# Conformer convolution stage: taps re-divided between TensorE and VectorE, diagonals double-buffered, scratch buffers moved, and the pw1 step order changed on ScalarE and VectorE

A Trainium2 kernel in raw Bass, reviewed for correctness before it was run.

## The reference

~~~python
import jax, jax.numpy as jnp
from jax import lax
import numpy as np
D_MODEL = 1024
BATCH = 1
SEQ = 512
DEPTH = 2
N_MIXERS = 2
N_A_LAYERS = (DEPTH + 1) // 2
N_B_LAYERS = DEPTH // 2
CONV_KERNEL = 31
POOL_WINDOWS = (2, 4, 8, 16)
N_POOL_GROUPS = len(POOL_WINDOWS)
POOL_GROUP_DIM = D_MODEL // N_POOL_GROUPS
D_FF = ((8 * D_MODEL // 3 + 127) // 128) * 128
FFN_CONV_KERNEL = 3
RMS_EPS = 1e-6
LN_EPS = 1e-5
kernel_name = "hybrid_conformerconv_msnpool_convffn"
def rmsnorm(x, g):
    xf = x.astype(jnp.float32)
    y = xf * lax.rsqrt(jnp.mean(xf * xf, axis=-1, keepdims=True) + RMS_EPS)
    return (y * g.astype(jnp.float32)).astype(x.dtype)
def layernorm(x, g, b):
    xf = x.astype(jnp.float32)
    mu = jnp.mean(xf, axis=-1, keepdims=True)
    var = jnp.mean(jnp.square(xf - mu), axis=-1, keepdims=True)
    y = (xf - mu) * lax.rsqrt(var + LN_EPS)
    return (y * g.astype(jnp.float32) + b.astype(jnp.float32)).astype(x.dtype)
def causal_dwconv(x, w, b):
    k, c = w.shape
    y = lax.conv_general_dilated(
        x, w[:, None, :].astype(x.dtype),
        window_strides=(1,), padding=((k - 1, 0),),
        dimension_numbers=("NWC", "WIO", "NWC"),
        feature_group_count=c)
    return y + b
def conformer_conv_module(h, w_pw1, b_pw1, w_dw, b_dw, ln_g, ln_b, w_pw2, b_pw2):
    d = h.shape[-1]
    a = jnp.einsum("bsd,de->bse", h, w_pw1) + b_pw1
    u = a[..., :d] * jax.nn.sigmoid(a[..., d:])
    u = causal_dwconv(u, w_dw, b_dw)
    u = jax.nn.silu(layernorm(u, ln_g, ln_b))
    return jnp.einsum("bsd,de->bse", u, w_pw2) + b_pw2
def multiscale_pool_mixer(h, w_grp, b_grp, scale):
    bsz, s, d = h.shape
    hf = h.astype(jnp.float32)
    cs = jnp.concatenate(
        [jnp.zeros((bsz, 1, d), jnp.float32), lax.cumsum(hf, axis=1)], axis=1)
    t = jnp.arange(s)
    outs = []
    for g, w in enumerate(POOL_WINDOWS):
        sl = slice(g * POOL_GROUP_DIM, (g + 1) * POOL_GROUP_DIM)
        c = cs[..., sl]
        lagged = jnp.pad(c[:, : s + 1 - w], ((0, 0), (w - 1, 0), (0, 0)))
        win_sum = c[:, 1:] - lagged
        cnt = jnp.minimum(t + 1, w).astype(jnp.float32)[None, :, None]
        outs.append(win_sum / cnt - hf[..., sl])
    pooled = jnp.stack(outs, axis=2).astype(h.dtype)
    mixed = jnp.einsum("bsgc,gce->bsge", pooled, w_grp).reshape(bsz, s, d)
    return scale * (mixed + b_grp)
def conv_ffn(h, w_up, w_dw, b_dw, w_down):
    up = jnp.einsum("bsd,df->bsf", h, w_up)
    act, gate = up[..., :D_FF], up[..., D_FF:]
    act = causal_dwconv(act, w_dw, b_dw)
    return jnp.einsum("bsf,fd->bsd", jax.nn.silu(act) * gate, w_down)
def setup_inputs(seed: int = 0) -> dict:
    key = jax.random.key(seed)
    ks = jax.random.split(key, 24)
    f32 = jnp.float32
    D, G, Cg = D_MODEL, N_POOL_GROUPS, POOL_GROUP_DIM
    nrm = lambda k, shape, sc: jax.random.normal(k, shape, f32) * sc
    gain = lambda k, shape: 1.0 + 0.05 * jax.random.normal(k, shape, f32)
    return {
        "x": jax.random.normal(ks[0], (BATCH, SEQ, D), f32),
        "norm_mix": gain(ks[1], (DEPTH, D)),
        "norm_ffn": gain(ks[2], (DEPTH, D)),
        "conv_w_pw1": nrm(ks[3], (N_A_LAYERS, D, 2 * D), D ** -0.5),
        "conv_b_pw1": nrm(ks[4], (N_A_LAYERS, 2 * D), 0.02),
        "conv_w_dw": nrm(ks[5], (N_A_LAYERS, CONV_KERNEL, D), CONV_KERNEL ** -0.5),
        "conv_b_dw": nrm(ks[6], (N_A_LAYERS, D), 0.02),
        "conv_ln_g": gain(ks[7], (N_A_LAYERS, D)),
        "conv_ln_b": nrm(ks[8], (N_A_LAYERS, D), 0.02),
        "conv_w_pw2": nrm(ks[9], (N_A_LAYERS, D, D), D ** -0.5),
        "conv_b_pw2": nrm(ks[10], (N_A_LAYERS, D), 0.02),
        "pool_w": nrm(ks[11], (N_B_LAYERS, G, Cg, Cg), Cg ** -0.5),
        "pool_b": nrm(ks[12], (N_B_LAYERS, D), 0.02),
        "pool_scale": gain(ks[13], (N_B_LAYERS, D)),
        "ffn_w_up": nrm(ks[14], (DEPTH, D, 2 * D_FF), D ** -0.5),
        "ffn_w_dw": nrm(ks[15], (DEPTH, FFN_CONV_KERNEL, D_FF), FFN_CONV_KERNEL ** -0.5),
        "ffn_b_dw": nrm(ks[16], (DEPTH, D_FF), 0.02),
        "ffn_w_down": nrm(ks[17], (DEPTH, D_FF, D), D_FF ** -0.5),
        "final_norm": gain(ks[18], (D,)),
    }
def reference(x, norm_mix, norm_ffn, conv_w_pw1, conv_b_pw1, conv_w_dw, conv_b_dw,
              conv_ln_g, conv_ln_b, conv_w_pw2, conv_b_pw2, pool_w, pool_b, pool_scale,
              ffn_w_up, ffn_w_dw, ffn_b_dw, ffn_w_down, final_norm):
    ia, ib = 0, 0
    for i in range(DEPTH):
        h = rmsnorm(x, norm_mix[i])
        if i % N_MIXERS == 0:
            x = x + conformer_conv_module(
                h, conv_w_pw1[ia], conv_b_pw1[ia], conv_w_dw[ia], conv_b_dw[ia],
                conv_ln_g[ia], conv_ln_b[ia], conv_w_pw2[ia], conv_b_pw2[ia])
            ia += 1
        else:
            x = x + multiscale_pool_mixer(h, pool_w[ib], pool_b[ib], pool_scale[ib])
            ib += 1
        h = rmsnorm(x, norm_ffn[i])
        x = x + conv_ffn(h, ffn_w_up[i], ffn_w_dw[i], ffn_b_dw[i], ffn_w_down[i])
    return rmsnorm(x, final_norm)
_drawn_inputs = setup_inputs
def setup_inputs(seed=0):
    import zlib
    import numpy as np
    out = dict(_drawn_inputs(seed))
    spreads = {}
    factors = {'conv_b_pw1': 4.253,
     'conv_ln_b': 5.035,
     'conv_b_pw2': 3.193,
     'pool_b': 4.289,
     'ffn_b_dw': 4.644}
    for name, (base, spread) in spreads.items():
        noise = np.random.default_rng([zlib.crc32(name.encode()), seed]).standard_normal(out[name].shape)
        drawn = base * np.exp(spread * noise) if base else spread * noise
        out[name] = __import__('jax').numpy.asarray(drawn.astype(out[name].dtype))
    for name, factor in factors.items():
        out[name] = (out[name] * factor).astype(out[name].dtype)
    return out
~~~

## The kernel before

This version passed the check below.

~~~python
import concourse.bass as bass
from concourse import mybir
from contextlib import ExitStack
P = 128
D = 1024
T = 512
FF = 2816
KD = D // P
KF = FF // P
UNIT = 8 * 2 * P
DOWN_K = KF // 2
DOWN_UNIT = DOWN_K * P
POOL_UNIT = 2 * 2 * 2 * P
TAPS = 31
PAD = TAPS - 1
WINDOWS = (2, 4, 8, 16)
RMS_EPS = 1e-6
LN_EPS = 1e-5
DEPTH = 2
PW1_STEPS = 4
PW2_STEPS = 2
UP_STEPS = KF // 2
DOWN_STEPS = KD
M_PW1 = 0
M_PW2 = M_PW1 + PW1_STEPS
M_UP = [M_PW2 + PW2_STEPS, 0]
M_DOWN = [M_UP[0] + UP_STEPS, 0]
M_POOL = M_DOWN[0] + DOWN_STEPS
M_UP[1] = M_POOL + 1
M_DOWN[1] = M_UP[1] + UP_STEPS
DRAINED_PW1, DRAINED_UP, DRAINED_POOL = 0, (PW1_STEPS, PW1_STEPS + UP_STEPS + 2), PW1_STEPS + UP_STEPS
X_PW2, X_DOWN, X_POOL = 0, (KD, 3 * KD), 2 * KD
H_IN, H_PW2, H_POOL = 0, KD, 2 * KD
Q_IN, Q_PW2, Q_DOWN, Q_POOL = 0, KD, (2 * KD, 4 * KD), 3 * KD
S_IN, S_PW2, S_DOWN, S_POOL = 0, KD + 1, (2 * (KD + 1), 4 * (KD + 1)), 3 * (KD + 1)
COL = {}
_at = 0
for _name, _n in [("mix0", KD), ("mix1", KD), ("ffn0", KD), ("ffn1", KD), ("final", KD), ("b_pw1", 2 * KD),
                  ("b_dw", KD), ("ln_g", KD), ("ln_b", KD), ("b_pw2", KD), ("pool_b", KD), ("pool_s", KD),
                  ("w_dw", KD * TAPS), ("ffn_dw", DEPTH * KF * 4)]:
    COL[_name] = _at
    _at += _n
N_COLS = _at
PE_TAPS = [12, 12, 12, 15]
MAX_PE_TAPS = max(PE_TAPS)
BANK_SUM, BANK_CONV, BANK_MEAN = 4, 5, 7
def build(nc, x_in, vecs, ident_in, w_pw1, w_pw2, w_up, w_down, w_pool, out):
    f32, f32r = mybir.dt.float32, mybir.dt.float32r
    ALU, ACT = mybir.AluOpType, mybir.ActivationFunctionType
    MUL, ADD, SUB = ALU.mult, ALU.add, ALU.subtract
    ctx = ExitStack()
    with ctx:
        at = [nc.sbuf_base]
        def place(name, shape, dt, offset=None):
            size = 4
            for n in shape[1:]:
                size *= n
            size = (size + 31) // 32 * 32
            if offset is None:
                offset = at[0]
                at[0] += size
            return nc.alloc_sbuf_tensor_at(name, shape, dt, offset=offset)
        at[0] = (at[0] + 31) // 32 * 32
        par = place("par", [P, N_COLS], f32)
        ident = place("ident", [P, P], f32)
        ones = place("ones", [P, P], f32)
        eps = place("eps", [P, 2], f32)
        inv_count = place("inv_count", [P, 16], f32)
        x_res = place("x_res", [P, KD, T], f32)
        h_hi = place("h_hi", [P, KD, T], f32r)
        h_lo = place("h_lo", [P, KD, T], f32r)
        w_raw = [place(f"w_raw{s}", [P, UNIT], f32) for s in range(2)]
        w_hi = [place(f"w_hi{s}", [P, UNIT], f32r) for s in range(2)]
        w_lo = [place(f"w_lo{s}", [P, UNIT], f32r) for s in range(2)]
        rms = place("rms", [P, T], f32)
        sumsq = place("sumsq", [P, T], f32)
        sq = place("sq", [P, 2, T], f32)
        act_in = place("act_in", [P, 2, 2 + T], f32)
        y = place("y", [P, 2, T], f32)
        U_HI = at[0]
        u_hi = place("u_hi", [P, KF, T], f32r)
        U_LO = at[0]
        u_lo = place("u_lo", [P, KF, T], f32r)
        v_hi, v_lo = u_lo[:, 0:KD, :], u_lo[:, KD:2 * KD, :]
        conv_out = place("conv_out", [P, KD, T], f32, U_HI)
        o = U_HI + KD * T * 4
        glu = place("glu", [P, 2, PAD + T], f32, o)
        glu_hi = place("glu_hi", [P, 2, PAD + T], f32r, o + 4352)
        glu_lo = place("glu_lo", [P, 2, PAD + T], f32r, o + 2 * 4352)
        tap_sum = place("tap_sum", [P, 2, T], f32, o + 3 * 4352)
        val = place("val", [P, 2, T], f32, o + 3 * 4352 + 4096)
        gate = place("gate", [P, 2, T], f32, o + 3 * 4352 + 2 * 4096)
        tap_hi = place("tap_hi", [P, KD * TAPS], f32r, U_LO)
        tap_lo = place("tap_lo", [P, KD * TAPS], f32r, U_LO + 1024)
        diag_hi = [place(f"diag_hi{t}", [P, MAX_PE_TAPS, P], f32r, U_LO + 2048 + t * MAX_PE_TAPS * 512) for t in range(2)]
        diag_lo = [place(f"diag_lo{t}", [P, MAX_PE_TAPS, P], f32r, U_LO + 2048 + (2 + t) * MAX_PE_TAPS * 512) for t in range(2)]
        mean = place("mean", [P, T], f32, o)
        rstd = place("rstd", [P, T], f32, o + 2048)
        pool_h = place("pool_h", [P, 2, 16 + T], f32, U_HI)
        win_a = place("win_a", [P, 2, 16 + T], f32, U_HI + 4224)
        win_b = place("win_b", [P, 2, 16 + T], f32, U_HI + 2 * 4224)
        pooled = place("pooled", [P, 2, T], f32, U_HI + 3 * 4224)
        out_sb = place("out_sb", [P, KD, T], f32, U_HI)
        bank = [ctx.enter_context(nc.psum_tensor(f"bank{b}", [P, T], f32)) for b in range(8)]
        def sem(name):
            return ctx.enter_context(nc.semaphore(name))
        def sems(name, n=2):
            return [sem(f"{name}{i}") for i in range(n)]
        par_loaded, ident_loaded, out_stored = sem("par_loaded"), sem("ident_loaded"), sem("out_stored")
        x_loaded = sems("x_loaded", 4)
        raw_loaded = sems("raw_loaded")
        w_rounded = sems("w_rounded")
        w_split = sems("w_split")
        unit_done = sems("unit_done")
        drained = sems("drained", 4)
        x_updated, h_rounded, h_split = sem("x_updated"), sem("h_rounded"), sem("h_split")
        squared, summed = sem("squared"), sem("summed")
        stat_mm, root_done, rms_ready = sem("stat_mm"), sem("root_done"), sem("rms_ready")
        consts_set, memory_cleared = sem("consts_set"), sem("memory_cleared")
        taps_split, tap_rounded = sem("taps_split"), sem("tap_rounded")
        diag_ready = sems("diag_ready")
        gate_ready, glu_done = sems("gate_ready"), sems("glu_done")
        glu_rounded, glu_split = sems("glu_rounded"), sems("glu_split")
        tap_step = sems("tap_step")
        conv_mm, conv_drained = sems("conv_mm"), sem("conv_drained")
        mean_mm, mean_ready, centred = sem("mean_mm"), sem("mean_ready"), sem("centred")
        dev_squared, dev_summed = sem("dev_squared"), sem("dev_summed")
        std_ready, rstd_ready = sem("std_ready"), sem("rstd_ready")
        normed, swished, v_rounded, v_split = sem("normed"), sem("swished"), sem("v_rounded"), sem("v_split")
        tap2_done, tap1_done, conv3_done = sems("tap2_done"), sems("tap1_done"), sems("conv3_done")
        silu_done, act_scaled = sems("silu_done"), sems("act_scaled")
        u_rounded, u_split = sems("u_rounded"), sems("u_split")
        pool_step, pooled_done = sem("pool_step"), sem("pooled_done")
        out_ready = sem("out_ready")
        def col(name, i, n=1):
            return par[:, bass.ds(COL[name] + i, n)]
        def flat(ap):
            return ap.rearrange("p a t -> p (a t)")
        def chunk(tensor, c):
            return flat(tensor[:, bass.ds(c, 1), :])
        def as_f32(ap):
            return ap.bitcast(f32)
        block = ctx.enter_context(nc.Block())
        @block.sync
        def _(sp):
            sp.dma_start(par[:, :], vecs).then_inc(par_loaded, 16)
            sp.dma_start(x_res[:, 0:2, :], x_in[:, 0:2, :]).then_inc(x_loaded[0], 16)
            def load_step(source, first, m, columns, wait=True):
                for s in range(2):
                    if wait:
                        sp.wait_ge(w_split[s], m)
                    sp.dma_start(w_raw[s][:, 0:columns], source[first + s]).then_inc(raw_loaded[s], 16)
            load_step(w_pw1, 0, M_PW1, UNIT, wait=False)
            for q in range(1, 4):
                sp.dma_start(x_res[:, 2 * q:2 * q + 2, :], x_in[:, 2 * q:2 * q + 2, :]).then_inc(x_loaded[q], 16)
            sp.dma_start(ident[:, :], ident_in).then_inc(ident_loaded, 16)
            with sp.Fori(1, PW1_STEPS) as i:
                load_step(w_pw1, 2 * i, M_PW1 + i, UNIT)
            with sp.Fori(0, PW2_STEPS) as i:
                load_step(w_pw2, 2 * i, M_PW2 + i, UNIT)
            for layer in range(DEPTH):
                if layer == 1:
                    load_step(w_pool, 0, M_POOL, POOL_UNIT)
                with sp.Fori(0, UP_STEPS) as i:
                    load_step(w_up, 2 * i + 2 * UP_STEPS * layer, M_UP[layer] + i, UNIT)
                with sp.Fori(0, DOWN_STEPS) as e:
                    load_step(w_down, 2 * e + 2 * DOWN_STEPS * layer, M_DOWN[layer] + e, DOWN_UNIT)
            for c in range(KD):
                sp.wait_ge(out_ready, c + 1)
                sp.dma_start(out[:, c, :], out_sb[:, c, :]).then_inc(out_stored, 16)
            sp.wait_ge(out_stored, 16 * KD)
        @block.gpsimd
        def _(pool):
            nc.gpsimd.memset(ones[:, :], 1.0).then_inc(consts_set, 1)
            nc.gpsimd.memset(eps[:, 0:1], RMS_EPS).then_inc(consts_set, 1)
            nc.gpsimd.memset(eps[:, 1:2], LN_EPS).then_inc(consts_set, 1)
            nc.gpsimd.memset(act_in[:, :, 0:2], 0.0).then_inc(consts_set, 1)
            nc.gpsimd.memset(glu[:, :, 0:PAD], 0.0).then_inc(consts_set, 1)
            for t in range(max(WINDOWS) - 1):
                nc.gpsimd.memset(inv_count[:, t:t + 1], 1.0 / (t + 1)).then_inc(consts_set, 1)
        CONSTS = 5 + max(WINDOWS) - 1
        @block.scalar
        def _(act):
            def round_unit(s, m, columns, first=False):
                act.wait_ge(raw_loaded[s], 16 * (m + 1))
                if not first:
                    act.wait_ge(unit_done[s], m)
                nc.scalar.activation(w_hi[s][:, 0:columns], w_raw[s][:, 0:columns], ACT.Copy).then_inc(w_rounded[s], 1)
            def round_x(c, norm, s_index, t):
                if norm is not None:
                    nc.scalar.activation(chunk(h_hi, c), chunk(x_res, c), ACT.Copy, scale=col(norm, c)).then_inc(h_rounded, 1)
                act.wait_ge(summed, s_index)
                nc.scalar.activation(sq[:, t, :], chunk(x_res, c), ACT.Square).then_inc(squared, 1)
            def root(n):
                act.wait_ge(stat_mm, n + 1)
                nc.scalar.activation(rms[:, :], bank[BANK_SUM][:, :], ACT.Sqrt, scale=1.0 / D, bias=eps[:, 0:1]).then_inc(root_done, 1)
            act.wait_ge(par_loaded, 16)
            act.wait_ge(consts_set, CONSTS)
            for c in range(KD):
                act.wait_ge(x_loaded[c // 2], 16)
                round_x(c, "mix0", S_IN + max(c, 1), c % 2)
                if c == 1:
                    for s in range(2):
                        round_unit(s, M_PW1, UNIT, first=True)
                if c == 5:
                    nc.scalar.activation(tap_hi[:, :], par[:, COL["w_dw"]:COL["w_dw"] + KD * TAPS], ACT.Copy).then_inc(tap_rounded, 1)
            root(0)
            def diagonals(i, t):
                if i == 0 and t == 0:
                    act.wait_ge(ident_loaded, 16)
                    act.wait_ge(taps_split, 1)
                if i:
                    act.wait_ge(conv_mm[t], i)
                for k in range(PE_TAPS[i]):
                    w = (2 * i + t) * TAPS + k
                    nc.scalar.activation(diag_hi[t][:, k, :], ident[:, :], ACT.Copy, scale=as_f32(tap_hi[:, w:w + 1])).then_inc(diag_ready[t], 1)
                    nc.scalar.activation(diag_lo[t][:, k, :], ident[:, :], ACT.Copy, scale=as_f32(tap_lo[:, w:w + 1])).then_inc(diag_ready[t], 1)
            diagonals(0, 0)
            for i in range(PW1_STEPS):
                round_unit(0, M_PW1 + i + 1, UNIT)
                for t in range(2):
                    act.wait_ge(drained[2 + t], DRAINED_PW1 + i + 1)
                    nc.scalar.activation(gate[:, t, :], gate[:, t, :], ACT.Sigmoid, bias=col("b_pw1", KD + 2 * i + t)).then_inc(gate_ready[t], 1)
                for t in range(2):
                    act.wait_ge(glu_done[t], i + 1)
                    if i:
                        act.wait_ge(conv_mm[t], i)
                    nc.scalar.activation(glu_hi[:, t, :], glu[:, t, :], ACT.Copy).then_inc(glu_rounded[t], 1)
                round_unit(1, M_PW1 + i + 1, UNIT)
                if i == 0:
                    diagonals(0, 1)
                else:
                    diagonals(i, 0)
                    diagonals(i, 1)
            act.wait_ge(mean_mm, 1)
            nc.scalar.activation(mean[:, :], bank[BANK_MEAN][:, :], ACT.Copy, scale=1.0 / D).then_inc(mean_ready, 1)
            for c in range(KD):
                act.wait_ge(centred, c + 1)
                if c >= 2:
                    act.wait_ge(dev_summed, c - 1)
                nc.scalar.activation(sq[:, c % 2, :], conv_out[:, c, :], ACT.Square).then_inc(dev_squared, 1)
            act.wait_ge(dev_summed, KD)
            nc.scalar.activation(rstd[:, :], bank[BANK_SUM][:, :], ACT.Sqrt, scale=1.0 / D, bias=eps[:, 1:2]).then_inc(std_ready, 1)
            for c in range(KD):
                act.wait_ge(normed, c + 1)
                nc.scalar.activation(conv_out[:, c, :], conv_out[:, c, :], ACT.Silu, scale=col("ln_g", c), bias=col("ln_b", c)).then_inc(swished, 1)
                act.wait_ge(swished, c + 1)
                nc.scalar.activation(v_hi[:, c, :], conv_out[:, c, :], ACT.Copy).then_inc(v_rounded, 1)
            def pw2_step(j, next_m):
                for s in range(2):
                    for t in range(2):
                        c = 4 * j + 2 * s + t
                        act.wait_ge(x_updated, X_PW2 + c + 1)
                        round_x(c, "ffn0", S_PW2 + c, t)
                    round_unit(s, next_m, UNIT)
            for j in range(PW2_STEPS):
                pw2_step(j, M_PW2 + j + 1)
            def up_step(layer, i, columns):
                m, f = M_UP[layer], DRAINED_UP[layer]
                n = layer * UP_STEPS
                for t in range(2):
                    act.wait_ge(drained[t], f + i + 1)
                    w = COL["ffn_dw"] + 4 * (layer * KF + t) + 8 * i
                    nc.scalar.activation(y[:, t, :], act_in[:, t, 2:2 + T], ACT.Identity,
                                         scale=par[:, bass.ds(w + 2, 1)], bias=par[:, bass.ds(w + 3, 1)]).then_inc(tap2_done[t], 1)
                round_unit(0, m + i + 1, columns)
                for t in range(2):
                    act.wait_ge(conv3_done[t], n + i + 1)
                    nc.scalar.activation(y[:, t, :], y[:, t, :], ACT.Silu).then_inc(silu_done[t], 1)
                for t in range(2):
                    act.wait_ge(drained[2 + t], f + i + 1)
                    nc.scalar.activation(chunk(u_hi, 2 * i + t), y[:, t, :], ACT.Copy).then_inc(u_rounded[t], 1)
                round_unit(1, m + i + 1, columns)
            def down_step(layer, j, columns):
                m = M_DOWN[layer]
                for t in range(2):
                    round_unit(0, m + 2 * j + t + 1, columns[t])
                    act.wait_ge(x_updated, X_DOWN[layer] + 2 * j + t + 1)
                    round_x(2 * j + t, None, S_DOWN[layer] + 2 * j + t, t)
                    round_unit(1, m + 2 * j + t + 1, columns[t])
            for layer in range(DEPTH):
                if layer == 1:
                    root(2)
                    for c in range(KD):
                        act.wait_ge(pooled_done, c + 1)
                        nc.scalar.activation(v_hi[:, c, :], pooled[:, c % 2, :], ACT.Copy).then_inc(v_rounded, 1)
                    for s in range(2):
                        for e in range(4 * s, 4 * s + 4):
                            act.wait_ge(x_updated, X_POOL + e + 1)
                            round_x(e, "ffn1", S_POOL + e, e % 2)
                        round_unit(s, M_UP[1], UNIT)
                root(1 if layer == 0 else 3)
                with act.Fori(0, UP_STEPS - 1) as i:
                    up_step(layer, i, UNIT)
                up_step(layer, UP_STEPS - 1, DOWN_UNIT)
                with act.Fori(0, DOWN_STEPS // 2 - 1) as j:
                    down_step(layer, j, (DOWN_UNIT, DOWN_UNIT))
                j = DOWN_STEPS // 2 - 1
                if layer == 0:
                    down_step(layer, j, (DOWN_UNIT, POOL_UNIT))
                else:
                    m = M_DOWN[1] + 2 * j + 1
                    for t in range(2):
                        if t == 0:
                            round_unit(0, m, DOWN_UNIT)
                        act.wait_ge(x_updated, X_DOWN[1] + 2 * j + t + 1)
                        round_x(2 * j + t, None, S_DOWN[1] + 2 * j + t, t)
                        if t == 0:
                            round_unit(1, m, DOWN_UNIT)
            root(4)
        @block.vector
        def _(dve):
            V = nc.vector
            def split_unit(s, m, columns):
                dve.wait_ge(w_rounded[s], m + 1)
                V.tensor_tensor(w_lo[s][:, 0:columns], w_raw[s][:, 0:columns], as_f32(w_hi[s][:, 0:columns]), SUB).then_inc(w_split[s], 1)
            def clear_sums():
                V.memset(sumsq[:, :], 0.0).then_inc(summed, 1)
            def split_x(c, norm, h_index, q_index, s_index, t):
                if norm is not None:
                    dve.wait_ge(h_rounded, h_index + 1)
                    V.scalar_tensor_tensor(chunk(h_lo, c), chunk(x_res, c), col(norm, c), as_f32(chunk(h_hi, c)), MUL, SUB).then_inc(h_split, 1)
                dve.wait_ge(squared, q_index + 1)
                dve.wait_ge(summed, s_index + 1)
                V.tensor_tensor(sumsq[:, :], sumsq[:, :], sq[:, t, :], ADD).then_inc(summed, 1)
            def inverse(n):
                dve.wait_ge(root_done, n + 1)
                V.reciprocal(rms[:, :], rms[:, :]).then_inc(rms_ready, 1)
                dve.wait_ge(rms_ready, n + 1)
            clear_sums()
            dve.wait_ge(par_loaded, 16)
            for c in range(KD):
                dve.wait_ge(x_loaded[c // 2], 16)
                split_x(c, "mix0", H_IN + c, Q_IN + c, S_IN + c, c % 2)
                if c == 1:
                    for s in range(2):
                        split_unit(s, M_PW1, UNIT)
                if c == 5:
                    dve.wait_ge(tap_rounded, 1)
                    V.tensor_tensor(tap_lo[:, :], par[:, COL["w_dw"]:COL["w_dw"] + KD * TAPS], as_f32(tap_hi[:, :]), SUB).then_inc(taps_split, 1)
            inverse(0)
            dve.wait_ge(consts_set, CONSTS)
            steps_before = [sum(TAPS - n for n in PE_TAPS[:i]) for i in range(PW1_STEPS)]
            def taps(i):
                for k in range(PE_TAPS[i], TAPS):
                    for t in range(2):
                        c = 2 * i + t
                        src, w = glu[:, t, k:k + T], col("w_dw", c * TAPS + k)
                        if k == PE_TAPS[i]:
                            V.tensor_scalar(tap_sum[:, t, :], src, w, col("b_dw", c), MUL, ADD).then_inc(tap_step[t], 1)
                        else:
                            dve.wait_ge(tap_step[t], steps_before[i] + k - PE_TAPS[i])
                            V.scalar_tensor_tensor(tap_sum[:, t, :], src, w, tap_sum[:, t, :], MUL, ADD).then_inc(tap_step[t], 1)
            def conv_sum(i):
                for t in range(2):
                    dve.wait_ge(tap_step[t], steps_before[i] + TAPS - PE_TAPS[i])
                    dve.wait_ge(conv_mm[t], i + 1)
                    V.tensor_tensor(conv_out[:, 2 * i + t, :], bank[BANK_CONV + t][:, :], tap_sum[:, t, :], ADD).then_inc(conv_drained, 1)
            for i in range(PW1_STEPS):
                for t in range(2):
                    dve.wait_ge(unit_done[0], M_PW1 + i + 1)
                    V.tensor_tensor(val[:, t, :], bank[t][:, :], rms[:, :], MUL).then_inc(drained[t], 1)
                split_unit(0, M_PW1 + i + 1, UNIT)
                if i:
                    taps(i - 1)
                for t in range(2):
                    dve.wait_ge(unit_done[1], M_PW1 + i + 1)
                    V.tensor_tensor(gate[:, t, :], bank[2 + t][:, :], rms[:, :], MUL).then_inc(drained[2 + t], 1)
                if i:
                    conv_sum(i - 1)
                for t in range(2):
                    dve.wait_ge(gate_ready[t], i + 1)
                    dve.wait_ge(drained[t], DRAINED_PW1 + i + 1)
                    V.scalar_tensor_tensor(glu[:, t, PAD:PAD + T], val[:, t, :], col("b_pw1", 2 * i + t), gate[:, t, :], ADD, MUL).then_inc(glu_done[t], 1)
                for t in range(2):
                    dve.wait_ge(glu_rounded[t], i + 1)
                    V.tensor_tensor(glu_lo[:, t, :], glu[:, t, :], as_f32(glu_hi[:, t, :]), SUB).then_inc(glu_split[t], 1)
                split_unit(1, M_PW1 + i + 1, UNIT)
            taps(PW1_STEPS - 1)
            conv_sum(PW1_STEPS - 1)
            dve.wait_ge(mean_ready, 1)
            for c in range(KD):
                V.tensor_tensor(conv_out[:, c, :], conv_out[:, c, :], mean[:, :], SUB).then_inc(centred, 1)
            clear_sums()
            dve.wait_ge(std_ready, 1)
            V.reciprocal(rstd[:, :], rstd[:, :]).then_inc(rstd_ready, 1)
            dve.wait_ge(rstd_ready, 1)
            def split_v(c):
                dve.wait_ge(v_rounded, c + 1)
                V.tensor_tensor(v_lo[:, c, :], conv_out[:, c, :], as_f32(v_hi[:, c, :]), SUB).then_inc(v_split, 1)
            for c in range(KD):
                V.tensor_tensor(conv_out[:, c, :], conv_out[:, c, :], rstd[:, :], MUL).then_inc(normed, 1)
                if c >= 2:
                    split_v(c - 2)
            split_v(KD - 2)
            split_v(KD - 1)
            for j in range(PW2_STEPS):
                for s in range(2):
                    for t in range(2):
                        c = 4 * j + 2 * s + t
                        dve.wait_ge(unit_done[s], M_PW2 + j + 1)
                        V.scalar_tensor_tensor(x_res[:, c, :], bank[2 * s + t][:, :], col("b_pw2", c), x_res[:, c, :], ADD, ADD).then_inc(x_updated, 1)
                    for t in range(2):
                        c = 4 * j + 2 * s + t
                        split_x(c, "ffn0", H_PW2 + c, Q_PW2 + c, S_PW2 + c, t)
                    split_unit(s, M_PW2 + j + 1, UNIT)
            def up_step(layer, i, columns):
                m = M_UP[layer]
                n = layer * UP_STEPS
                w = [COL["ffn_dw"] + 4 * (layer * KF + t) + 8 * i for t in range(2)]
                for t in range(2):
                    dve.wait_ge(unit_done[0], m + i + 1)
                    V.tensor_tensor(act_in[:, t, 2:2 + T], bank[t][:, :], rms[:, :], MUL).then_inc(drained[t], 1)
                split_unit(0, m + i + 1, columns)
                for t in range(2):
                    dve.wait_ge(tap2_done[t], n + i + 1)
                    V.scalar_tensor_tensor(y[:, t, :], act_in[:, t, 1:1 + T], par[:, bass.ds(w[t] + 1, 1)], y[:, t, :], MUL, ADD).then_inc(tap1_done[t], 1)
                for t in range(2):
                    dve.wait_ge(tap1_done[t], n + i + 1)
                    V.scalar_tensor_tensor(y[:, t, :], act_in[:, t, 0:T], par[:, bass.ds(w[t], 1)], y[:, t, :], MUL, ADD).then_inc(conv3_done[t], 1)
                for t in range(2):
                    dve.wait_ge(silu_done[t], n + i + 1)
                    V.tensor_tensor(y[:, t, :], y[:, t, :], rms[:, :], MUL).then_inc(act_scaled[t], 1)
                for t in range(2):
                    dve.wait_ge(act_scaled[t], n + i + 1)
                    dve.wait_ge(unit_done[1], m + i + 1)
                    V.tensor_tensor(y[:, t, :], bank[2 + t][:, :], y[:, t, :], MUL).then_inc(drained[2 + t], 1)
                for t in range(2):
                    dve.wait_ge(u_rounded[t], n + i + 1)
                    V.tensor_tensor(chunk(u_lo, 2 * i + t), y[:, t, :], as_f32(chunk(u_hi, 2 * i + t)), SUB).then_inc(u_split[t], 1)
                split_unit(1, m + i + 1, columns)
            def down_step(layer, j, columns):
                m = M_DOWN[layer]
                for t in range(2):
                    e = 2 * j + t
                    if columns[t]:
                        split_unit(0, m + e + 1, columns[t])
                    dve.wait_ge(unit_done[1], m + e + 1)
                    V.tensor_tensor(chunk(x_res, e), bank[t][:, :], chunk(x_res, e), ADD).then_inc(x_updated, 1)
                    split_x(e, None, None, Q_DOWN[layer] + e, S_DOWN[layer] + e, t)
                    if columns[t]:
                        split_unit(1, m + e + 1, columns[t])
            def split_pooled(c):
                dve.wait_ge(v_rounded, KD + c + 1)
                V.tensor_tensor(v_lo[:, c, :], pooled[:, c % 2, :], as_f32(v_hi[:, c, :]), SUB).then_inc(v_split, 1)
            for layer in range(DEPTH):
                if layer == 1:
                    inverse(2)
                    for buffer in (pool_h, win_a, win_b):
                        V.memset(buffer[:, :, 0:16], 0.0).then_inc(pool_step, 1)
                    steps = 3
                    for c in range(KD):
                        group, t = c // 2, c % 2
                        w = WINDOWS[group]
                        V.scalar_tensor_tensor(pool_h[:, t, 16:], x_res[:, c, :], col("mix1", c), rms[:, :], MUL, MUL).then_inc(pool_step, 1)
                        steps += 1
                        dve.wait_ge(pool_step, steps)
                        src, reach, dst = pool_h, 1, win_a
                        while reach < w:
                            V.tensor_tensor(dst[:, t, 16:], src[:, t, 16:], src[:, t, 16 - reach:16 - reach + T], ADD).then_inc(pool_step, 1)
                            steps += 1
                            dve.wait_ge(pool_step, steps)
                            src, dst = dst, (win_b if dst is win_a else win_a)
                            reach *= 2
                        V.tensor_tensor(dst[:, t, 16:16 + w - 1], src[:, t, 16:16 + w - 1], inv_count[:, 0:w - 1], MUL).then_inc(pool_step, 1)
                        steps += 1
                        dve.wait_ge(pool_step, steps)
                        if c >= 2:
                            dve.wait_ge(v_rounded, KD + c - 1)
                        V.tensor_tensor(pooled[:, t, 0:w - 1], dst[:, t, 16:16 + w - 1], pool_h[:, t, 16:16 + w - 1], SUB).then_inc(pool_step, 1)
                        V.scalar_tensor_tensor(pooled[:, t, w - 1:T], src[:, t, 16 + w - 1:16 + T], 1.0 / w, pool_h[:, t, 16 + w - 1:16 + T], MUL, SUB).then_inc(pooled_done, 1)
                        steps += 1
                        if c >= 1:
                            split_pooled(c - 1)
                    split_pooled(KD - 1)
                    clear_sums()
                    dve.wait_ge(v_split, 2 * KD)
                    for s in range(2):
                        for b in range(4):
                            e = 4 * s + b
                            dve.wait_ge(unit_done[s], M_POOL + 1)
                            V.tensor_scalar(pooled[:, b % 2, :], bank[b][:, :], col("pool_b", e), col("pool_s", e), ADD, MUL).then_inc(drained[b], 1)
                            dve.wait_ge(drained[b], DRAINED_POOL + s + 1)
                            V.tensor_tensor(x_res[:, e, :], pooled[:, b % 2, :], x_res[:, e, :], ADD).then_inc(x_updated, 1)
                            if b % 2:
                                for c in (e - 1, e):
                                    split_x(c, "ffn1", H_POOL + c, Q_POOL + c, S_POOL + c, c % 2)
                        split_unit(s, M_UP[1], UNIT)
                inverse(1 if layer == 0 else 3)
                with dve.Fori(0, UP_STEPS - 1) as i:
                    up_step(layer, i, UNIT)
                up_step(layer, UP_STEPS - 1, DOWN_UNIT)
                clear_sums()
                with dve.Fori(0, DOWN_STEPS // 2 - 1) as j:
                    down_step(layer, j, (DOWN_UNIT, DOWN_UNIT))
                down_step(layer, DOWN_STEPS // 2 - 1, (DOWN_UNIT, POOL_UNIT if layer == 0 else 0))
            inverse(4)
            for c in range(KD):
                V.scalar_tensor_tensor(out_sb[:, c, :], x_res[:, c, :], col("final", c), rms[:, :], MUL, MUL).then_inc(out_ready, 1)
        @block.tensor
        def _(pe):
            M = nc.tensor
            def three_passes(dst, s, w_at, hi, lo, start, stop):
                a, b = w_hi[s][:, w_at:w_at + P], w_lo[s][:, w_at:w_at + P]
                M.matmul(dst, a, hi, start=start, stop=False)
                M.matmul(dst, a, lo, start=False, stop=False)
                return M.matmul(dst, b, hi, start=False, stop=stop)
            def unit(s, m, hi, lo, before=None):
                pe.wait_ge(w_split[s], m + 1)
                for k in range(KD):
                    if before:
                        before(k)
                    for t in range(2):
                        last = three_passes(bank[2 * s + t][:, :], s, (2 * k + t) * P, hi[:, k, :], lo[:, k, :], k == 0, k == KD - 1)
                last.then_inc(unit_done[s], 1)
            def wait_drained(banks, count):
                for b in banks:
                    pe.wait_ge(drained[b], count)
            def sum_channels(n):
                pe.wait_ge(summed, (KD + 1) * (n + 1))
                M.matmul(bank[BANK_SUM][:, :], ones[:, :], sumsq[:, :], start=True, stop=True).then_inc(stat_mm, 1)
            def h_chunks(first):
                def before(k):
                    if k == 0 or k >= 6:
                        pe.wait_ge(h_split, first + max(k + 1, 6))
                return before
            def v_chunks(first):
                def before(k):
                    pe.wait_ge(v_split, first + k + 1)
                return before
            def tensor_taps(i):
                n = PE_TAPS[i]
                for t in range(2):
                    pe.wait_ge(diag_ready[t], 2 * sum(PE_TAPS[:i + 1]))
                    pe.wait_ge(glu_split[t], i + 1)
                    if i:
                        pe.wait_ge(conv_drained, 2 * (i - 1) + t + 1)
                    for k in range(n):
                        hi, lo = glu_hi[:, t, k:k + T], glu_lo[:, t, k:k + T]
                        dst = bank[BANK_CONV + t][:, :]
                        M.matmul(dst, diag_hi[t][:, k, :], hi, start=k == 0, stop=False)
                        M.matmul(dst, diag_hi[t][:, k, :], lo, start=False, stop=False)
                        last = M.matmul(dst, diag_lo[t][:, k, :], hi, start=False, stop=k == n - 1)
                    last.then_inc(conv_mm[t], 1)
            def sum_for_mean(i):
                for c in (2 * i, 2 * i + 1):
                    pe.wait_ge(conv_drained, c + 1)
                    last = M.matmul(bank[BANK_MEAN][:, :], ones[:, :], conv_out[:, c, :], start=c == 0, stop=c == KD - 1)
                if i == PW1_STEPS - 1:
                    last.then_inc(mean_mm, 1)
            pe.wait_ge(consts_set, CONSTS)
            for i in range(PW1_STEPS):
                for s in range(2):
                    if i:
                        wait_drained((2 * s, 2 * s + 1), DRAINED_PW1 + i)
                    unit(s, M_PW1 + i, h_hi, h_lo, (lambda k: pe.wait_ge(h_split, H_IN + k + 1)) if i == 0 and s == 0 else None)
                    if i == 0 and s == 0:
                        sum_channels(0)
                if i >= 2:
                    sum_for_mean(i - 2)
                if i:
                    tensor_taps(i - 1)
            sum_for_mean(PW1_STEPS - 2)
            tensor_taps(PW1_STEPS - 1)
            sum_for_mean(PW1_STEPS - 1)
            for c in range(KD):
                pe.wait_ge(dev_squared, c + 1)
                M.matmul(bank[BANK_SUM][:, :], ones[:, :], sq[:, c % 2, :], start=c == 0, stop=c == KD - 1).then_inc(dev_summed, 1)
            for j in range(PW2_STEPS):
                for s in range(2):
                    if j:
                        pe.wait_ge(x_updated, X_PW2 + 4 * (j - 1) + 2 * s + 2)
                    unit(s, M_PW2 + j, v_hi, v_lo, v_chunks(0) if j == 0 and s == 0 else None)
            def up_step(layer, i, norm=None):
                h = h_chunks(H_PW2 if layer == 0 else H_POOL)
                for s in range(2):
                    wait_drained((2 * s, 2 * s + 1), DRAINED_UP[layer] + i)
                    unit(s, M_UP[layer] + i, h_hi, h_lo, h)
                    if s == 0 and norm is not None:
                        sum_channels(norm)
            def down_step(layer, j):
                for t in range(2):
                    e = 2 * j + t
                    pe.wait_ge(drained[t], DRAINED_UP[layer] + UP_STEPS)
                    pe.wait_ge(x_updated, X_DOWN[layer] + e - 1)
                    for s in range(2):
                        pe.wait_ge(w_split[s], M_DOWN[layer] + e + 1)
                        for b in range(2):
                            pe.wait_ge(u_split[b], UP_STEPS * layer + ((DOWN_K + 1) // 2 if s == 0 else UP_STEPS))
                        for k in range(DOWN_K):
                            kk = s * DOWN_K + k
                            last = three_passes(bank[t][:, :], s, k * P, u_hi[:, kk, :], u_lo[:, kk, :], kk == 0, kk == KF - 1)
                        last.then_inc(unit_done[s], 1)
            for layer in range(DEPTH):
                if layer == 1:
                    sum_channels(2)
                    for s in range(2):
                        pe.wait_ge(w_split[s], M_POOL + 1)
                        for b in range(4):
                            if s:
                                wait_drained((b,), DRAINED_POOL + s)
                            group = 2 * s + b // 2
                            pe.wait_ge(v_split, KD + 2 * group + 2)
                            for k in range(2):
                                c = 2 * group + k
                                last = three_passes(bank[b][:, :], s, ((b // 2) * 2 + k) * 2 * P + (b % 2) * P, v_hi[:, c, :], v_lo[:, c, :], k == 0, k == 1)
                        last.then_inc(unit_done[s], 1)
                up_step(layer, 0, norm=1 if layer == 0 else 3)
                with pe.Fori(1, UP_STEPS) as i:
                    up_step(layer, i)
                with pe.Fori(0, DOWN_STEPS // 2) as j:
                    down_step(layer, j)
            sum_channels(4)
def _columns(v):
    return v.reshape(-1, P).T
def kernel(**inputs):
    import numpy as np
    import concourse.bacc as bacc
    from concourse.bass_utils import run_bass_kernel_spmd
    a = {k: np.asarray(v) for k, v in inputs.items()}
    w_dw = a["conv_w_dw"][0].reshape(TAPS, KD, P).transpose(2, 1, 0).reshape(P, KD * TAPS)
    ffn_dw = np.concatenate([a["ffn_w_dw"], a["ffn_b_dw"][:, None, :]], axis=1)
    ffn_dw = ffn_dw.reshape(DEPTH, 4, KF, P).transpose(3, 0, 2, 1).reshape(P, DEPTH * KF * 4)
    vecs = np.concatenate(
        [_columns(v) for v in (a["norm_mix"][0], a["norm_mix"][1], a["norm_ffn"][0], a["norm_ffn"][1], a["final_norm"],
                               a["conv_b_pw1"][0], a["conv_b_dw"][0], a["conv_ln_g"][0], a["conv_ln_b"][0],
                               a["conv_b_pw2"][0], a["pool_b"][0], a["pool_scale"][0])] + [w_dw, ffn_dw], axis=1)
    pw1 = a["conv_w_pw1"][0].reshape(KD, P, 2, PW1_STEPS, 2 * P).transpose(3, 2, 1, 0, 4).reshape(2 * PW1_STEPS, P, UNIT)
    pw2 = a["conv_w_pw2"][0].reshape(KD, P, 2 * PW2_STEPS, 2 * P).transpose(2, 1, 0, 3).reshape(2 * PW2_STEPS, P, UNIT)
    up = a["ffn_w_up"].reshape(DEPTH, KD, P, 2, UP_STEPS, 2 * P).transpose(0, 4, 3, 2, 1, 5).reshape(DEPTH * 2 * UP_STEPS, P, UNIT)
    down = a["ffn_w_down"].reshape(DEPTH, 2, DOWN_K, P, DOWN_STEPS, P).transpose(0, 4, 1, 3, 2, 5).reshape(DEPTH * 2 * DOWN_STEPS, P, DOWN_UNIT)
    pool = a["pool_w"][0].reshape(2, 2, 2, P, 2 * P).transpose(0, 3, 1, 2, 4).reshape(2, P, POOL_UNIT)
    arrays = {
        "x": a["x"][0].reshape(T, KD, P).transpose(2, 1, 0),
        "vecs": vecs,
        "ident": np.eye(P, dtype=np.float32),
        "w_pw1": pw1, "w_pw2": pw2, "w_up": up, "w_down": down, "w_pool": pool,
    }
    arrays = {k: np.ascontiguousarray(v) for k, v in arrays.items()}
    nc = bacc.Bacc("TRN2", target_bir_lowering=False, num_devices=1)
    args = [nc.dram_tensor(k, v.shape, mybir.dt.float32, kind="ExternalInput").ap() for k, v in arrays.items()]
    out = nc.dram_tensor("out", (P, KD, T), mybir.dt.float32, kind="ExternalOutput").ap()
    build(nc, *args, out)
    r = run_bass_kernel_spmd(nc, [arrays], core_ids=[0])
    return np.ascontiguousarray(r.results[0]["out"].transpose(2, 1, 0).reshape(1, T, D))
~~~

## The change

The change shortens the pw1 and depthwise-convolution phase by taking work off its critical path. ScalarE builds the diagonal tap matrices one step ahead into two sets chosen by `i % 2`, and room for the second set comes from letting `val` and `gate` borrow `y` and `act_in`, which are idle until the FFN. VectorE's taps are cut at `EARLY_TAPS`, so the gate drain and the second weight split run between the halves and TensorE gets its next unit sooner. The tap division becomes 11, 12, 12, 14.

~~~diff
--- before.py
+++ after.py
@@ -40,10 +40,11 @@
                   ("w_dw", KD * TAPS), ("ffn_dw", DEPTH * KF * 4)]:
     COL[_name] = _at
     _at += _n
 N_COLS = _at
-PE_TAPS = [12, 12, 12, 15]
-MAX_PE_TAPS = max(PE_TAPS)
+PE_TAPS = [11, 12, 12, 14]
+DIAG_TAPS = [max(PE_TAPS[0::2]), max(PE_TAPS[1::2])]
+EARLY_TAPS = 18
 BANK_SUM, BANK_CONV, BANK_MEAN = 4, 5, 7
 def build(nc, x_in, vecs, ident_in, w_pw1, w_pw2, w_up, w_down, w_pool, out):
     f32, f32r = mybir.dt.float32, mybir.dt.float32r
     ALU, ACT = mybir.AluOpType, mybir.ActivationFunctionType
@@ -87,14 +88,18 @@
         glu = place("glu", [P, 2, PAD + T], f32, o)
         glu_hi = place("glu_hi", [P, 2, PAD + T], f32r, o + 4352)
         glu_lo = place("glu_lo", [P, 2, PAD + T], f32r, o + 2 * 4352)
         tap_sum = place("tap_sum", [P, 2, T], f32, o + 3 * 4352)
-        val = place("val", [P, 2, T], f32, o + 3 * 4352 + 4096)
-        gate = place("gate", [P, 2, T], f32, o + 3 * 4352 + 2 * 4096)
-        tap_hi = place("tap_hi", [P, KD * TAPS], f32r, U_LO)
-        tap_lo = place("tap_lo", [P, KD * TAPS], f32r, U_LO + 1024)
-        diag_hi = [place(f"diag_hi{t}", [P, MAX_PE_TAPS, P], f32r, U_LO + 2048 + t * MAX_PE_TAPS * 512) for t in range(2)]
-        diag_lo = [place(f"diag_lo{t}", [P, MAX_PE_TAPS, P], f32r, U_LO + 2048 + (2 + t) * MAX_PE_TAPS * 512) for t in range(2)]
+        val, gate = y, act_in[:, :, 2:2 + T]
+        o_taps = o + 3 * 4352 + 4096
+        tap_hi = place("tap_hi", [P, KD * TAPS], f32r, o_taps)
+        tap_lo = place("tap_lo", [P, KD * TAPS], f32r, o_taps + 1024)
+        o_diag = [o_taps + 2048, o_taps + 2048 + 4 * DIAG_TAPS[0] * P * 4]
+        diag_hi = [[place(f"diag_hi{q}{t}", [P, DIAG_TAPS[q], P], f32r, o_diag[q] + t * DIAG_TAPS[q] * P * 4)
+                    for t in range(2)] for q in range(2)]
+        diag_lo = [[place(f"diag_lo{q}{t}", [P, DIAG_TAPS[q], P], f32r, o_diag[q] + (2 + t) * DIAG_TAPS[q] * P * 4)
+                    for t in range(2)] for q in range(2)]
+        assert o_diag[1] + 4 * DIAG_TAPS[1] * P * 4 <= U_HI + 2 * KF * T * 4
         mean = place("mean", [P, T], f32, o)
         rstd = place("rstd", [P, T], f32, o + 2048)
         pool_h = place("pool_h", [P, 2, 16 + T], f32, U_HI)
         win_a = place("win_a", [P, 2, 16 + T], f32, U_HI + 4224)
@@ -208,31 +213,30 @@
             def diagonals(i, t):
                 if i == 0 and t == 0:
                     act.wait_ge(ident_loaded, 16)
                     act.wait_ge(taps_split, 1)
-                if i:
-                    act.wait_ge(conv_mm[t], i)
+                if i >= 2:
+                    act.wait_ge(conv_mm[t], i - 1)
                 for k in range(PE_TAPS[i]):
                     w = (2 * i + t) * TAPS + k
-                    nc.scalar.activation(diag_hi[t][:, k, :], ident[:, :], ACT.Copy, scale=as_f32(tap_hi[:, w:w + 1])).then_inc(diag_ready[t], 1)
-                    nc.scalar.activation(diag_lo[t][:, k, :], ident[:, :], ACT.Copy, scale=as_f32(tap_lo[:, w:w + 1])).then_inc(diag_ready[t], 1)
+                    nc.scalar.activation(diag_hi[i % 2][t][:, k, :], ident[:, :], ACT.Copy, scale=as_f32(tap_hi[:, w:w + 1])).then_inc(diag_ready[t], 1)
+                    nc.scalar.activation(diag_lo[i % 2][t][:, k, :], ident[:, :], ACT.Copy, scale=as_f32(tap_lo[:, w:w + 1])).then_inc(diag_ready[t], 1)
             diagonals(0, 0)
+            diagonals(0, 1)
             for i in range(PW1_STEPS):
                 round_unit(0, M_PW1 + i + 1, UNIT)
                 for t in range(2):
                     act.wait_ge(drained[2 + t], DRAINED_PW1 + i + 1)
                     nc.scalar.activation(gate[:, t, :], gate[:, t, :], ACT.Sigmoid, bias=col("b_pw1", KD + 2 * i + t)).then_inc(gate_ready[t], 1)
+                round_unit(1, M_PW1 + i + 1, UNIT)
                 for t in range(2):
                     act.wait_ge(glu_done[t], i + 1)
                     if i:
                         act.wait_ge(conv_mm[t], i)
                     nc.scalar.activation(glu_hi[:, t, :], glu[:, t, :], ACT.Copy).then_inc(glu_rounded[t], 1)
-                round_unit(1, M_PW1 + i + 1, UNIT)
-                if i == 0:
-                    diagonals(0, 1)
-                else:
-                    diagonals(i, 0)
-                    diagonals(i, 1)
+                if i < PW1_STEPS - 1:
+                    diagonals(i + 1, 0)
+                    diagonals(i + 1, 1)
             act.wait_ge(mean_mm, 1)
             nc.scalar.activation(mean[:, :], bank[BANK_MEAN][:, :], ACT.Copy, scale=1.0 / D).then_inc(mean_ready, 1)
             for c in range(KD):
                 act.wait_ge(centred, c + 1)
@@ -340,10 +344,10 @@
                     V.tensor_tensor(tap_lo[:, :], par[:, COL["w_dw"]:COL["w_dw"] + KD * TAPS], as_f32(tap_hi[:, :]), SUB).then_inc(taps_split, 1)
             inverse(0)
             dve.wait_ge(consts_set, CONSTS)
             steps_before = [sum(TAPS - n for n in PE_TAPS[:i]) for i in range(PW1_STEPS)]
-            def taps(i):
-                for k in range(PE_TAPS[i], TAPS):
+            def taps(i, first=0, last=TAPS):
+                for k in range(max(first, PE_TAPS[i]), last):
                     for t in range(2):
                         c = 2 * i + t
                         src, w = glu[:, t, k:k + T], col("w_dw", c * TAPS + k)
                         if k == PE_TAPS[i]:
@@ -361,22 +365,23 @@
                     dve.wait_ge(unit_done[0], M_PW1 + i + 1)
                     V.tensor_tensor(val[:, t, :], bank[t][:, :], rms[:, :], MUL).then_inc(drained[t], 1)
                 split_unit(0, M_PW1 + i + 1, UNIT)
                 if i:
-                    taps(i - 1)
+                    taps(i - 1, last=EARLY_TAPS)
                 for t in range(2):
                     dve.wait_ge(unit_done[1], M_PW1 + i + 1)
                     V.tensor_tensor(gate[:, t, :], bank[2 + t][:, :], rms[:, :], MUL).then_inc(drained[2 + t], 1)
+                split_unit(1, M_PW1 + i + 1, UNIT)
                 if i:
+                    taps(i - 1, first=EARLY_TAPS)
                     conv_sum(i - 1)
                 for t in range(2):
                     dve.wait_ge(gate_ready[t], i + 1)
                     dve.wait_ge(drained[t], DRAINED_PW1 + i + 1)
                     V.scalar_tensor_tensor(glu[:, t, PAD:PAD + T], val[:, t, :], col("b_pw1", 2 * i + t), gate[:, t, :], ADD, MUL).then_inc(glu_done[t], 1)
                 for t in range(2):
                     dve.wait_ge(glu_rounded[t], i + 1)
                     V.tensor_tensor(glu_lo[:, t, :], glu[:, t, :], as_f32(glu_hi[:, t, :]), SUB).then_inc(glu_split[t], 1)
-                split_unit(1, M_PW1 + i + 1, UNIT)
             taps(PW1_STEPS - 1)
             conv_sum(PW1_STEPS - 1)
             dve.wait_ge(mean_ready, 1)
             for c in range(KD):
@@ -537,11 +542,11 @@
                         pe.wait_ge(conv_drained, 2 * (i - 1) + t + 1)
                     for k in range(n):
                         hi, lo = glu_hi[:, t, k:k + T], glu_lo[:, t, k:k + T]
                         dst = bank[BANK_CONV + t][:, :]
-                        M.matmul(dst, diag_hi[t][:, k, :], hi, start=k == 0, stop=False)
-                        M.matmul(dst, diag_hi[t][:, k, :], lo, start=False, stop=False)
-                        last = M.matmul(dst, diag_lo[t][:, k, :], hi, start=False, stop=k == n - 1)
+                        M.matmul(dst, diag_hi[i % 2][t][:, k, :], hi, start=k == 0, stop=False)
+                        M.matmul(dst, diag_hi[i % 2][t][:, k, :], lo, start=False, stop=False)
+                        last = M.matmul(dst, diag_lo[i % 2][t][:, k, :], hi, start=False, stop=k == n - 1)
                     last.then_inc(conv_mm[t], 1)
             def sum_for_mean(i):
                 for c in (2 * i, 2 * i + 1):
                     pe.wait_ge(conv_drained, c + 1)
~~~

## The check

The check is the build for the chip, then a run in the instruction-level simulator with its race detector on. The run must end, and the outputs must be finite and agree with the reference within bounds. The ways it can end:

A. it passes
B. a data race: two accesses to the same memory (SBUF, PSUM or DRAM) that nothing orders, a PSUM bank conflict among them
C. a semaphore race: a wait that different increments can meet, or an increment or clear that is not ordered with a wait and can change what the wait sees
D. deadlock or hang: instructions wait on each other for ever, whether the build finds the cycle, the simulator stops, or the run times out
E. NaN or inf turns up in an output or on the way
F. wrong values: finite, but they differ from the reference by more than the check allows
G. a read of memory that was never written or still holds another tile's data, or an access out of bounds
H. the build refuses the kernel: no space, an operand or instruction that the hardware rules do not allow, or a check of the builder such as low-precision accumulation
I. the chip stops the program with an error

## The review, before the run

**Placement.** With offsets from U_HI, `conv_out` ends at 16384, which is `o`.
- `tap_sum` ends at o+17152 = 33536, which is `o_taps`. `tap_hi` and `tap_lo` fill 33536 to 35584.
- `DIAG_TAPS` is [12, 14]. Set 0 spans 35584 to 60160 and set 1 spans 60160 to 88832.
- The limit in the assert is 90112, so it holds. Set 0 serves steps 0 and 2 (11 and 12 taps), and set 1 serves steps 1 and 3 (12 and 14), so no index overruns.

**Diagonals against later tenants.** `v_hi` (45056 to 61440) and `v_lo` (61440 to 77824) lie over both sets. The last diagonal read is in `tensor_taps(3)`. It raises `conv_mm`, which `conv_sum(3)` waits for; then come `conv_drained`, the mean matmul and `act.wait_ge(mean_mm, 1)`. ScalarE and VectorE both write v after that chain. `u_hi` and `u_lo` are written later still.

**Diagonal reuse.** `diagonals(i, t)` waits for `conv_mm[t]` at `i - 1` when `i >= 2`. Step 2 overwrites step 0's set after count 1, and step 3 overwrites step 1's after count 2. Steps 0 and 1 write fresh memory. PE waits for `diag_ready` at 22, 46, 70 and 98, and ScalarE raises it in that order.

**`val = y`.** VectorE writes it, waits on `drained[t]`, and reads it in the GLU. ScalarE first writes `y` in the FFN. By then it has waited on `glu_done` 4 and on a later `drained[t]`, so the last GLU read is behind it.

**`gate = act_in[:, :, 2:2 + T]`.** The order is VectorE write, `drained[2+t]`, ScalarE sigmoid in place, `gate_ready`, VectorE read. The two zero columns lie outside the view, and both engines wait on `consts_set`. The FFN's write to `act_in` is on VectorE, after it waits for `glu_rounded`, which follows the last GLU read. Slicing an AP by an integer is already done with `v_hi`.

**Split taps.** VectorE counts per step are 20, 19, 19 and 17, so `steps_before` is 0, 20, 39, 58. For step 0 the early half covers k = 11..17, giving 7 increments. The late half starts with a wait for 0 + 18 - 11 = 7. The initialising `tensor_scalar` stays in the early half because every `PE_TAPS` value is below 18. `glu` is overwritten only after the late half and `conv_sum(i - 1)`.

**Deadlock, the place of least trust.** VectorE now blocks in `split_unit(1, i + 1)` before the late taps.
- That needs ScalarE's `round_unit(1, i + 1)`, which follows the sigmoids. Those need `drained[2+t]`, raised just before the split.
- Its other needs are `unit_done[1]` at i+1, already seen by VectorE, and a load that SP issues after the previous split.
- ScalarE reaches that point after `diagonals(i)`, which needs `conv_mm` at i-1. VectorE's `conv_sum(i - 2)` needed the same count one trip earlier.
- `glu_hi` needs `glu_done` i+1 and `conv_mm` i. PE's `tensor_taps(i - 1)` needs `glu_split` i, `diag_ready` and `conv_drained`, all from the previous trip.
- The last trip rounds and splits unit 4, which is pw2's first, and SP loads it.

No cycle appears in trips 0 to 3 or in the tail.

**Moved weight split.** `w_hi[1]` is rewritten after `unit_done[1]`. VectorE's read of the old value is covered by `w_split[1]`, the SP load and `raw_loaded[1]`. `w_lo[1]` is written after `w_rounded[1]`, which implies the PE unit is finished.

**`glu_hi`, `glu_lo`, PSUM.** `glu_hi` waits on `conv_mm`, and `glu_lo` follows `conv_sum(i - 1)`, which waits on it too. Banks 5 and 6 keep their `conv_drained` waits. The Trainium skill's PSUM page has the first matmul of a group clear the written-bits; `start=k == 0` still does that for each group.

**Semaphores, build, numerics.** Each touched compute semaphore has one incrementing engine. The new tensor names are distinct and offsets stay multiples of 32. Every tap 0..30 is still applied once, with the same three-pass split on PE, so values move only by rounding.

Chances: A 93%, B 2.5%, C 0.5%, D 1.5%, E 0.3%, F 0.8%, G 0.4%, H 0.9%, I 0.1%.

Forecast: A

## The result

The version passed the check.

## Why

The pass settles that the build, the race detector and the value comparison found nothing wrong. The reasons below come from reading the code. No run with a part left out is shown, so every "would have" here is not run.

**Order of the second weight split.** This is the riskiest place.
- On VectorE, trip i now runs `split_unit(1, M_PW1 + i + 1, UNIT)` before the late taps and before the GLU that raises `glu_done`. That split waits for `w_rounded[1]` at i + 2.
- On ScalarE, the matching `round_unit(1, M_PW1 + i + 1, UNIT)` was moved ahead of `act.wait_ge(glu_done[t], i + 1)`. Its own waits are for the load and `unit_done[1]` at i + 1, and in this trip the round of slot 0 and the sigmoids stand before it. VectorE's gate drain feeds the sigmoids just before the split.
- If the VectorE line alone had moved, ScalarE would have stood at `glu_done` with the round still ahead of it. VectorE would have stood at the split with the GLU still ahead of it, and neither could go on.

**Diagonals one step ahead.** ScalarE builds `diagonals(i + 1, t)` at the end of trip i, without waiting for PE's `tensor_taps(i)`.
- Two sets chosen by `i % 2` keep that safe. Step 1 writes set 1 while step 0 may still be unread in set 0.
- Step 2 returns to set 0 after `act.wait_ge(conv_mm[t], i - 1)`, count 1. Step 3 returns to set 1 after count 2.
- Inside the loop the `glu_hi` wait `act.wait_ge(conv_mm[t], i)` already gives the same count.
- With one set and these waits, `diagonals(1, t)` would have overwritten step 0's matrices with no wait for PE's reads of them.

**Space.** The sets end at offset 88832 from `U_HI`, against a limit of 90112. With the old division [12, 12, 12, 15] the second set would have ended at 90880, and the new `assert` would have stopped the build. The step from 15 to 14 is what makes the second set fit.

**Borrowed buffers.**
- `gate = act_in[:, :, 2:2 + T]` leaves the two zero columns alone. A slice `0:T` would have left gate values in them, and the FFN's causal convolution would have read those as padding.
- `val` is `y`. ScalarE's first FFN write to `y` waits for `drained[t]` at 5, which VectorE raises after its last GLU read.
- `act_in` is rewritten by VectorE only after that GLU as well.

**Later tenants.** `v_hi` and `v_lo` cover parts of both sets. Both are written after `act.wait_ge(mean_mm, 1)`, which comes after the last tap matmul through `conv_mm`, `conv_drained` and the mean sum.

**Split taps.** Each wait is the absolute count `steps_before[i] + k - PE_TAPS[i]`, so cutting the loop at 18 changes no number. For step 0 the late half begins at count 7, which the early half has raised. Counts per step are 20, 19, 19 and 17. A wait counted from the start of each half would have been met too early.

The result does not show whether the new order is faster, how far the output stands from the bound, or which of several overlapping waits are needed.

## On a chip

The order of accesses that the simulator checked rests on semaphores in the code, and the change leaves the `drained`, `conv_mm` and `conv_drained` waits on the PSUM banks in place. The Trainium skill's PSUM page says a collision on a bank and quadrant is a hardware error rather than a stall, so a chip run would still have to confirm that those waits suffice. Nothing shown settles speed or the rounding of the float32r passes on silicon.

## The review in hindsight

The forecast was right. The deciding step was the deadlock trace: "That needs ScalarE's `round_unit(1, i + 1)`, which follows the sigmoids. Those need `drained[2+t]`, raised just before the split." It lines up the two moved calls on both engines, where moving the VectorE call alone would have hung. The placement arithmetic and the `diag_ready` counts 22, 46, 70 and 98 also check out.

One real slip is harmless. The review says `glu_split`, `diag_ready` and `conv_drained` are "all from the previous trip". For `tensor_taps(i - 1)` the diagonals are built one trip earlier still, at the end of ScalarE's trip i - 2, or before the loop for step 0. This makes the wait easier to meet, so the conclusion stands.

The review also did not say that the old tap count of 15 would have overrun the assert, which explains part of the new division.

## What to carry to other kernels

When a wait is moved earlier on one engine, find the call on the other engine that satisfies it and check that this call does not sit behind something the first engine raises later. When a producer is moved a step ahead, count how many generations are live and match the buffer sets and the reuse wait to that number. When a buffer is borrowed from a later phase, check the parts that must keep their first contents, such as zero padding, and the first write of the later phase.
